# Expert stage: one PE progress semaphore replaces three, and the Vector engine's waits on the transposed activations are regrouped

A Trainium2 kernel in raw Bass, reviewed for correctness before it was run.

## The reference

~~~python
import math
import jax, jax.numpy as jnp
from jax import lax
import numpy as np
D_MODEL = 1024
BATCH = 1
SEQ = 2048
DEPTH = 1
MIX_WIDTH = D_MODEL
RG_WIDTH = MIX_WIDTH // 2
RG_BLOCKS = 8
RG_BLOCK = RG_WIDTH // RG_BLOCKS
CONV_WIDTH = 4
C_RG = 8.0
GLA_HEADS = 4
GLA_VAL = MIX_WIDTH - RG_WIDTH
GLA_KEY = GLA_VAL // 2
GLA_DK = GLA_KEY // GLA_HEADS
GLA_DV = GLA_VAL // GLA_HEADS
GATE_RANK = 16
GATE_NORM = 16.0
CHUNK = 64
IN_WIDTH = 2 * RG_WIDTH + 2 * GLA_KEY + 2 * GLA_VAL + GATE_RANK
N_GROUPS = 4
EXPERTS_PER_GROUP = 8
N_EXPERTS = N_GROUPS * EXPERTS_PER_GROUP
TOP_K = 2
D_EXPERT = D_MODEL
EXPERT_BLOCK = 128
EPS = 1e-6
kernel_name = "hymba_rglru_gla_hmoe_layer"
def rmsnorm(x, g):
    xf = x.astype(jnp.float32)
    y = xf * lax.rsqrt(jnp.mean(xf * xf, axis=-1, keepdims=True) + EPS)
    return (y * g.astype(jnp.float32)).astype(x.dtype)
def causal_depthwise_conv(x, w, b):
    c = x.shape[-1]
    y = lax.conv_general_dilated(
        x, w[:, None, :].astype(x.dtype), window_strides=(1,),
        padding=[(CONV_WIDTH - 1, 0)], dimension_numbers=("NWC", "WIO", "NWC"),
        feature_group_count=c)
    return y + b.astype(x.dtype)
def rg_lru(xc, w_a, b_a, w_x, b_x, lam):
    bsz, s, _ = xc.shape
    xf = xc.astype(jnp.float32)
    xh = xf.reshape(bsz, s, RG_BLOCKS, RG_BLOCK)
    r = jax.nn.sigmoid(jnp.einsum('bshi,hij->bshj', xh, w_a.astype(jnp.float32)) + b_a.astype(jnp.float32))
    i = jax.nn.sigmoid(jnp.einsum('bshi,hij->bshj', xh, w_x.astype(jnp.float32)) + b_x.astype(jnp.float32))
    r = r.reshape(bsz, s, RG_WIDTH)
    i = i.reshape(bsz, s, RG_WIDTH)
    log_a = -C_RG * r * jax.nn.softplus(-lam.astype(jnp.float32))
    a = jnp.exp(log_a)
    u = jnp.sqrt(-jnp.expm1(2.0 * log_a)) * (i * xf)
    def combine(e1, e2):
        a1, b1 = e1
        a2, b2 = e2
        return a1 * a2, a2 * b1 + b2
    _, h = lax.associative_scan(combine, (a, u), axis=1)
    return h
def gla_chunked(q, k, v, log_alpha):
    bsz, s, h, dk = q.shape
    dv = v.shape[-1]
    n = s // CHUNK
    def to_chunks(t):
        return t.reshape(bsz, n, CHUNK, h, t.shape[-1]).transpose(1, 0, 3, 2, 4)
    q, k, v, la = to_chunks(q * (dk ** -0.5)), to_chunks(k), to_chunks(v), to_chunks(log_alpha)
    b = jnp.cumsum(la, axis=3)
    b_last = b[:, :, :, -1:, :]
    q_s = q * jnp.exp(b)
    k_s = k * jnp.exp(-b)
    k_end = k * jnp.exp(b_last - b)
    decay = jnp.exp(b_last[:, :, :, 0, :])
    mask = jnp.tril(jnp.ones((CHUNK, CHUNK), dtype=bool))
    att = jnp.einsum('nbhid,nbhjd->nbhij', q_s, k_s)
    att = jnp.where(mask, att, 0.0)
    o_intra = jnp.einsum('nbhij,nbhje->nbhie', att, v)
    def step(state, inp):
        qc, kc, vc, dc = inp
        o = jnp.einsum('bhcd,bhde->bhce', qc, state)
        state = dc[..., None] * state + jnp.einsum('bhcd,bhce->bhde', kc, vc)
        return state, o
    s0 = jnp.zeros((bsz, h, dk, dv), jnp.float32)
    _, o_inter = lax.scan(step, s0, (q_s, k_end, v, decay))
    o = o_intra + o_inter
    return o.transpose(1, 0, 3, 2, 4).reshape(bsz, s, h, dv)
def mixer(hn, w_in, conv_w, conv_b, w_rg_a, b_rg_a, w_rg_x, b_rg_x, rg_lambda, rg_norm,
          w_alpha_up, b_alpha, gla_norm, w_out):
    bsz, s, _ = hn.shape
    proj = hn @ w_in.astype(hn.dtype)
    cuts = np.cumsum([RG_WIDTH, RG_WIDTH, GLA_KEY, GLA_KEY, GLA_VAL, GLA_VAL]).tolist()
    xr, yr, q, k, v, g, a_low = jnp.split(proj, cuts, axis=-1)
    xc = causal_depthwise_conv(xr, conv_w, conv_b)
    h_rg = rg_lru(xc, w_rg_a, b_rg_a, w_rg_x, b_rg_x, rg_lambda)
    y_rg = h_rg * jax.nn.gelu(yr.astype(jnp.float32))
    y_rg = rmsnorm(y_rg, rg_norm)
    gate_logits = a_low.astype(jnp.float32) @ w_alpha_up.astype(jnp.float32) + b_alpha.astype(jnp.float32)
    log_alpha = jax.nn.log_sigmoid(gate_logits) / GATE_NORM
    qh = q.astype(jnp.float32).reshape(bsz, s, GLA_HEADS, GLA_DK)
    kh = k.astype(jnp.float32).reshape(bsz, s, GLA_HEADS, GLA_DK)
    vh = v.astype(jnp.float32).reshape(bsz, s, GLA_HEADS, GLA_DV)
    lah = log_alpha.reshape(bsz, s, GLA_HEADS, GLA_DK)
    o = gla_chunked(qh, kh, vh, lah)
    o = rmsnorm(o, gla_norm) * jax.nn.silu(g.astype(jnp.float32).reshape(bsz, s, GLA_HEADS, GLA_DV))
    y_gla = o.reshape(bsz, s, GLA_VAL)
    y = jnp.concatenate([y_rg, y_gla], axis=-1).astype(hn.dtype)
    return y @ w_out.astype(hn.dtype)
def hierarchical_moe(hn, w_router_group, b_router_group, w_router_expert, b_router_expert,
                     w_exp_gate, w_exp_up, w_exp_down):
    bsz, s, d = hn.shape
    t = bsz * s
    xt = hn.reshape(t, d)
    pg = jax.nn.softmax((xt @ w_router_group.astype(xt.dtype)).astype(jnp.float32)
                        + b_router_group.astype(jnp.float32), axis=-1)
    g_idx = jnp.argmax(pg, axis=-1)
    g_w = jnp.max(pg, axis=-1)
    le = ((xt @ w_router_expert.astype(xt.dtype)).astype(jnp.float32)
          + b_router_expert.astype(jnp.float32)).reshape(t, N_GROUPS, EXPERTS_PER_GROUP)
    le = jnp.take_along_axis(le, g_idx[:, None, None], axis=1)[:, 0]
    pe = jax.nn.softmax(le, axis=-1)
    top_p, top_i = lax.top_k(pe, TOP_K)
    top_p = top_p / jnp.sum(top_p, axis=-1, keepdims=True)
    weights = g_w[:, None] * top_p
    experts = g_idx[:, None] * EXPERTS_PER_GROUP + top_i
    n_assign = t * TOP_K
    e_flat = experts.reshape(n_assign).astype(jnp.int32)
    w_flat = weights.reshape(n_assign)
    tok_flat = jnp.repeat(jnp.arange(t, dtype=jnp.int32), TOP_K)
    order = jnp.argsort(e_flat, stable=True)
    sorted_e = e_flat[order]
    counts = jnp.bincount(e_flat, length=N_EXPERTS).astype(jnp.int32)
    starts = jnp.cumsum(counts) - counts
    padded = ((counts + EXPERT_BLOCK - 1) // EXPERT_BLOCK) * EXPERT_BLOCK
    pends = jnp.cumsum(padded)
    pstarts = pends - padded
    rank = jnp.arange(n_assign, dtype=jnp.int32) - starts[sorted_e]
    dest = pstarts[sorted_e] + rank
    n_blocks = (n_assign + N_EXPERTS * (EXPERT_BLOCK - 1) + EXPERT_BLOCK - 1) // EXPERT_BLOCK
    cap = n_blocks * EXPERT_BLOCK
    slot_tok = jnp.zeros((cap,), jnp.int32).at[dest].set(tok_flat[order])
    slot_w = jnp.zeros((cap,), jnp.float32).at[dest].set(w_flat[order])
    block_start = jnp.arange(n_blocks, dtype=jnp.int32) * EXPERT_BLOCK
    block_e = jnp.clip(jnp.searchsorted(pends, block_start, side='right'), 0, N_EXPERTS - 1)
    xb = xt[slot_tok].reshape(n_blocks, EXPERT_BLOCK, d)
    def expert_block(args):
        xblk, e = args
        wg = w_exp_gate[e].astype(xblk.dtype)
        wu = w_exp_up[e].astype(xblk.dtype)
        wd = w_exp_down[e].astype(xblk.dtype)
        return (jax.nn.gelu(xblk @ wg) * (xblk @ wu)) @ wd
    yb = lax.map(expert_block, (xb, block_e)).reshape(cap, d)
    out = jnp.zeros((t, d), jnp.float32).at[slot_tok].add(yb.astype(jnp.float32) * slot_w[:, None])
    return out.astype(hn.dtype).reshape(bsz, s, d)
def setup_inputs(seed: int = 0) -> dict:
    key = jax.random.key(seed)
    ks = jax.random.split(key, 24)
    f32 = jnp.float32
    nrm = lambda k, shape, scale: jax.random.normal(k, shape, f32) * scale
    u = jax.random.uniform(ks[9], (DEPTH, RG_WIDTH), f32, minval=0.9, maxval=0.999)
    a0 = u ** (1.0 / C_RG)
    rg_lambda = jnp.log(a0) - jnp.log1p(-a0)
    return {
        "x": jax.random.normal(ks[0], (BATCH, SEQ, D_MODEL), f32),
        "norm_mix": 1.0 + nrm(ks[1], (DEPTH, D_MODEL), 0.02),
        "w_in": nrm(ks[2], (DEPTH, D_MODEL, IN_WIDTH), D_MODEL ** -0.5),
        "conv_w": nrm(ks[3], (DEPTH, CONV_WIDTH, RG_WIDTH), CONV_WIDTH ** -0.5),
        "conv_b": nrm(ks[4], (DEPTH, RG_WIDTH), 0.01),
        "w_rg_a": nrm(ks[5], (DEPTH, RG_BLOCKS, RG_BLOCK, RG_BLOCK), RG_BLOCK ** -0.5),
        "b_rg_a": nrm(ks[6], (DEPTH, RG_BLOCKS, RG_BLOCK), 0.01),
        "w_rg_x": nrm(ks[7], (DEPTH, RG_BLOCKS, RG_BLOCK, RG_BLOCK), RG_BLOCK ** -0.5),
        "b_rg_x": nrm(ks[8], (DEPTH, RG_BLOCKS, RG_BLOCK), 0.01),
        "rg_lambda": rg_lambda,
        "rg_norm": 1.0 + nrm(ks[10], (DEPTH, RG_WIDTH), 0.02),
        "w_alpha_up": nrm(ks[11], (DEPTH, GATE_RANK, GLA_KEY), GATE_RANK ** -0.5),
        "b_alpha": nrm(ks[12], (DEPTH, GLA_KEY), 0.01),
        "gla_norm": 1.0 + nrm(ks[13], (DEPTH, GLA_DV), 0.02),
        "w_out": nrm(ks[14], (DEPTH, MIX_WIDTH, D_MODEL), MIX_WIDTH ** -0.5),
        "norm_ffn": 1.0 + nrm(ks[15], (DEPTH, D_MODEL), 0.02),
        "w_router_group": nrm(ks[16], (DEPTH, D_MODEL, N_GROUPS), D_MODEL ** -0.5),
        "b_router_group": nrm(ks[17], (DEPTH, N_GROUPS), 0.01),
        "w_router_expert": nrm(ks[18], (DEPTH, D_MODEL, N_EXPERTS), D_MODEL ** -0.5),
        "b_router_expert": nrm(ks[19], (DEPTH, N_EXPERTS), 0.01),
        "w_exp_gate": nrm(ks[20], (DEPTH, N_EXPERTS, D_MODEL, D_EXPERT), D_MODEL ** -0.5),
        "w_exp_up": nrm(ks[21], (DEPTH, N_EXPERTS, D_MODEL, D_EXPERT), D_MODEL ** -0.5),
        "w_exp_down": nrm(ks[22], (DEPTH, N_EXPERTS, D_EXPERT, D_MODEL), D_EXPERT ** -0.5),
        "norm_final": 1.0 + nrm(ks[23], (D_MODEL,), 0.02),
    }
def reference(x, norm_mix, w_in, conv_w, conv_b, w_rg_a, b_rg_a, w_rg_x, b_rg_x, rg_lambda,
              rg_norm, w_alpha_up, b_alpha, gla_norm, w_out, norm_ffn, w_router_group,
              b_router_group, w_router_expert, b_router_expert, w_exp_gate, w_exp_up,
              w_exp_down, norm_final):
    h = x
    for l in range(DEPTH):
        hn = rmsnorm(h, norm_mix[l])
        h = h + mixer(hn, w_in[l], conv_w[l], conv_b[l], w_rg_a[l], b_rg_a[l], w_rg_x[l],
                      b_rg_x[l], rg_lambda[l], rg_norm[l], w_alpha_up[l], b_alpha[l],
                      gla_norm[l], w_out[l])
        hn = rmsnorm(h, norm_ffn[l])
        h = h + hierarchical_moe(hn, w_router_group[l], b_router_group[l], w_router_expert[l],
                                 b_router_expert[l], w_exp_gate[l], w_exp_up[l], w_exp_down[l])
    return rmsnorm(h, norm_final)
_drawn_inputs = setup_inputs
def setup_inputs(seed=0):
    import zlib
    import numpy as np
    out = dict(_drawn_inputs(seed))
    spreads = {}
    factors = {'b_rg_a': 33.571,
     'b_rg_x': 30.403,
     'b_alpha': 8.0,
     'gla_norm': 3.811,
     'b_router_group': 21.077,
     'b_router_expert': 12.573,
     'norm_final': 8.463,
     'rg_norm': 4.533,
     'norm_ffn': 3.444}
    for name, (base, spread) in spreads.items():
        noise = np.random.default_rng([zlib.crc32(name.encode()), seed]).standard_normal(out[name].shape)
        drawn = base * np.exp(spread * noise) if base else spread * noise
        out[name] = __import__('jax').numpy.asarray(drawn.astype(out[name].dtype))
    for name, factor in factors.items():
        out[name] = (out[name] * factor).astype(out[name].dtype)
    return out
~~~

## The kernel before

This version failed with a data race:

~~~text
PsumBankConflict: PSUM bank conflict (core 0): DVE READ(tp0) and the earlier Activation READ(tp0) both use PSUM bank 6, partitions 0-31, and nothing orders them: the earlier instruction is Activation instruction #442 and engine DVE is only synchronized with Activation instructions through #439. Two engines may not access one 2048-byte PSUM bank within the same 32-partition quadrant at the same time, reads included and whether or not their bytes overlap (here partitions 0-127 on Activation and 0-127 on DVE): the bank is one single-ported RAM per partition and the hardware does not arbitrate. On trn2 the NEFF runs to completion and NRT reports TRAINIUM_NC_ERROR_TYPE_PSUM_COLLISION (NRT_EXEC_COMPLETED_WITH_ERR, code 1004), a colliding read can return corrupted data and a colliding Activation or DVE write is mostly dropped; measured for every pairing of a PE write, an Activation read or write and a DVE read or write in one block, clean across quadrants and across banks. Order the two with a semaphore wait, or put them on different banks. (neuron-cc's scheduler fences such pairs, in a pass concourse does not run; Tile serializes the accesses to each PSUM bank.)
Prior Instruction I-3389 : ACT Activation out=[dt.float32r@xhi_set+384:[[1024, 128], [1, 128]]] in=[dt.float32@tp0_set+384:[[512, 128], [1, 128]], 0, dt.float32@nffn_set+3:[[8, 128], [1, 1]], 0] func=ActivationFunctionType.Copy  update:S[e_x_hi]++1
[cut]
~~~

Parts that the change does not touch are left out, as marked.

~~~python
from contextlib import ExitStack
import numpy as np
import concourse.bass as bass
from concourse import mybir
F32 = mybir.dt.float32
F32R = mybir.dt.float32r
I32 = mybir.dt.int32
U32 = mybir.dt.uint32
ALU = mybir.AluOpType
ACT = mybir.ActivationFunctionType
AX = mybir.AxisListType.X
P = 128
D = 1024
SEQ = 2048
KT = D // P
RG = 512
CT = RG // P
CONV = 4
HEADS = 4
DK = 64
DV = 128
HP = HEADS * DK // P
RANK = 16
CHUNK = 64
GT = 512
GROUPS = SEQ // GT
TT = GT // P
TILES = SEQ // P
NCH = GT // CHUNK
NG = 4
EPG = 8
NE = NG * EPG
NR = NG + NE
EPS = 1e-6
BLOCKS = (SEQ * 2 + NE * (P - 1) + P - 1) // P
SLOTS = (BLOCKS + 1) * P
GATE_NORM = 16.0
C_RG = 8.0
COL_X, COL_Y, COL_Q, COL_K, COL_V, COL_G, COL_A = 0, 512, 1024, 1280, 1536, 2048, 2560
IN_W = 2576
# ... lines 41 to 64 left out
RESULTS = ([(f"T{k}", "AV"[k % 2]) for k in range(KT)]
# ... lines 66 to 72 left out
           + [r for t in range(TT) for r in
              ([(f"O{t}{n}{h}", "V") for n in range(2) for h in "rg"]
               + ([(f"H{t-1}{q}", "AV"[q]) for q in range(2)] + [(f"R{t-1}", "V")] if t else []))]
           + [(f"H{TT-1}{q}", "AV"[q]) for q in range(2)] + [(f"R{TT-1}", "V")])
ORDER = [r for r, _ in RESULTS]
EMPTIED_BY = dict(RESULTS)
def build(nc, T, known):
# ... lines 80 to 83 left out
    h_dram = nc.dram_tensor("h_rows", (SEQ, D), F32, kind="Internal").ap()
    hn_dram = nc.dram_tensor("hn_rows", (SEQ, D), F32, kind="Internal").ap()
    slot_dram = nc.dram_tensor("slot_tok", (SLOTS, 1), I32, kind="Internal").ap()
    y_dram = nc.dram_tensor("y_rows", (BLOCKS * P, D), F32, kind="Internal").ap()
    with ExitStack() as ctx:
        def keep_sb(name, shape, dt=F32):
            return ctx.enter_context(nc.sbuf_tensor(name, shape, dt))
        def sem(name):
            return ctx.enter_context(nc.semaphore(name))
# ... lines 93 to 104 left out
def mixer(nc, T, known, tables, x_rows, w_in, h_dram, hn_dram, ident, ones, logits, nffn, sem):
    with ExitStack() as ctx:
        def sb(name, shape, dt=F32):
            return ctx.enter_context(nc.sbuf_tensor(name, shape, dt))
        def ps(name, shape, dt=F32):
            return ctx.enter_context(nc.psum_tensor(name, shape, dt))
# ... lines 111 to 176 left out
        S = {k: Steps(sem(f"m_steps_{k}"), known.get(k, {})) for k in "PAV"}
        PE_, A_, V_ = S["P"], S["A"], S["V"]
# ... lines 179 to 184 left out
        N_CONST = 15 + CONV + 4
# ... lines 186 to 252 left out
        def _(pool):
# ... lines 254 to 269 left out
            for k in range(KT):
                s = rgn[:, k:k + 1] if k < CT else glan[:]
                nc.gpsimd.tensor_scalar(wout[:, k], wout[:, k], s, None, ALU.mult).then_inc(wout_scaled, 1)
        @block.scalar
        def _(act):
            A = A_
# ... lines 276 to 293 left out
            with act.Fori(0, GROUPS) as g:
# ... lines 295 to 301 left out
                def kw_name(name):
                    return "e:" + name if EMPTIED_BY[name] == "A" else "a:" + name
                for i in range(2):
                    act.wait_ge(h_out[i], 64 * g)
# ... lines 306 to 354 left out
                for t in range(TT):
# ... lines 356 to 358 left out
                    for h in range(HEADS):
                        j = 32 + t * HEADS + h
                        nc.scalar.activation(junk[:, 0:DV] if h % 2 else junk[:, DV:2 * DV], ot[:, t, h * DV:(h + 1) * DV],
                                             ACT.Square, accum_out=stat[:, j:j + 1]).then_inc(*A.tick(f"os{t}{h}"))
                        own()
# ... lines 364 to 368 left out
                for t in range(TT + 1):
# ... lines 370 to 376 left out
                    if t:
# ... lines 378 to 380 left out
                        for k in range(4):
                            nc.scalar.activation(hn2T[:, k], big[i % 4][:, k * P:(k + 1) * P], ACT.Copy,
                                                 scale=nffn[:, k:k + 1]).then_inc(*A.tick(f"e:H{t-1}0" if k == 3 else None))
                tables["A"] = A.table()
        @block.vector
        def _(dve):
            V = V_
# ... lines 388 to 398 left out
            dve.wait_ge(*A_.before("p2"))
            nc.vector.tensor_scalar(sp[:, 1], lam[:], -1.0, 0.0, ALU.mult, ALU.max).then_inc(*V.tick())
            own()
            nc.vector.tensor_tensor(sp[:, 1], sp[:, 1], sp[:, 2], ALU.add).then_inc(*V.tick())
# ... lines 403 to 415 left out
            with dve.Fori(0, GROUPS) as g:
# ... lines 417 to 426 left out
                for c in range(CT):
# ... lines 428 to 430 left out
                    for j in range(1, CONV):
                        own()
                        nc.vector.scalar_tensor_tensor(xc[:, c], xr[:, c, j:j + GT], cw[:, c, j:j + 1], xc[:, c],
                                                       ALU.mult, ALU.add).then_inc(*V.tick(f"xc{c}" if j == CONV - 1 else None))
                own()
                nc.vector.tensor_copy(xr[:, :, 0:CONV - 1], xr[:, :, GT:GT + CONV - 1]).then_inc(*V.tick("halo"))
# ... lines 437 to 443 left out
                for c in range(HP):
                    own()
                    nc.vector.tensor_tensor_scan(bb[:, c], restart[:], z2[:, c], 0.0, ALU.mult, ALU.add).then_inc(*V.tick("b" if c == HP - 1 else None))
                def rg(c):
                    dve.wait_ge(*A_.at(f"th{c}", g))
# ... lines 449 to 472 left out
                for c in range(HP):
                    bc = bb[:, c].rearrange("p (n c) -> p n c", c=CHUNK)
                    nc.vector.tensor_tensor(z1[:, c].rearrange("p (n c) -> p n c", c=CHUNK),
                                            bc[:, :, CHUNK - 1:CHUNK].to_broadcast([P, NCH, CHUNK]), bc,
                                            ALU.subtract).then_inc(*V.tick("bend" if c else None))
                rg(1)
                dve.wait_ge(*A_.at("eend", g))
# ... lines 480 to 499 left out
                def keep(t):
# ... lines 501 to 503 left out
                    own()
                    dve.sem_inc(passed_v, 1)
                    nc.vector.copy_predicated(att[:, t % 2], keepm[:], attp[t % 2][:]).then_inc(*V.tick(f"keep{t}"))
                keep(0)
                for t in range(TT):
                    for ch in range(2):
# ... lines 510 to 514 left out
                        if ch == 1:
                            dve.wait_ge(*PE_.at(f"oc{t}", g))
                            own()
                        else:
                            own()
                        for c in range(HP):
                            nc.vector.scalar_tensor_tensor(st[:, (j + 1) % 2, c], st[:, j % 2, c], dc[:, c, j:j + 1],
                                                           kvp[:, ch, c], ALU.mult, ALU.add).then_inc(*V.tick(f"st{j+1}" if c else None))
                        if ch == 0 and t + 1 < TT:
                            keep(t + 1)
# ... lines 525 to 532 left out
                for t in range(TT):
                    for h in range(HEADS):
                        cs = slice(h * DV, (h + 1) * DV)
                        j = 64 + t * HEADS + h
                        nc.vector.scalar_tensor_tensor(ot[:, t, cs], ot[:, t, cs], stat[:, j:j + 1], sg[:, t, cs],
                                                       ALU.mult, ALU.mult).then_inc(*V.tick(f"on{t}" if h == HEADS - 1 else None))
                for t in range(TT + 1):
                    if t < TT:
# ... lines 541 to 558 left out
                    if t:
                        b = result(f"H{t-1}1")
                        for k in range(4):
                            nc.vector.tensor_scalar(hn2T[:, 4 + k], b[:, k * P:(k + 1) * P], nffn[:, 4 + k:5 + k], None,
                                                    ALU.mult).then_inc(*V.tick(f"e:H{t-1}1" if k == 3 else None))
                        b = result(f"R{t-1}")
                        if t < TT:
                            nc.vector.tensor_tensor(logits[:, bass.ds(g * TT + t - 1, 1), :], b[:, 0:NR].rearrange("p (a n) -> p a n", a=1),
                                                    rbias[:].rearrange("p (a n) -> p a n", a=1), ALU.add).then_inc(*V.tick(f"e:R{t-1}"))
                        else:
                            nc.vector.tensor_tensor(logits[:, bass.ds(g * TT + t - 1, 1), :], b[:, 0:NR].rearrange("p (a n) -> p a n", a=1),
                                                    rbias[:].rearrange("p (a n) -> p a n", a=1), ALU.add).then_inc(group_done, 1)
                tables["V"] = V.table()
        @block.tensor
        def _(pe):
            pe.wait_ge(consts_made, 8)
            pe.wait_ge(consts_in, 16 * N_CONST)
            with pe.Fori(0, GROUPS) as g:
                PE_.begin_loop(g)
                def bank(name):
                    i = ORDER.index(name)
                    if i >= 4:
                        E = A_ if EMPTIED_BY[ORDER[i - 4]] == "A" else V_
# ... lines 582 to 599 left out
                def tokens(n, t):
                    b = bank(f"{n}{t}")
                    pe.wait_ge(wvg_in, 32 * g + (16 if n == "V" else 32))
                    for k in range(KT):
                        m = nc.tensor.matmul(b[:], hnT[:, k, t * P:(t + 1) * P], wvg[:, k], start=(k == 0), stop=(k == KT - 1))
# ... lines 605 to 644 left out
                def rows_apart():
                    pe.wait_ge(*PE_.now())
                    pe.sem_inc(passed_p, 1)
                def scores(t):
                    if t >= 2:
                        pe.wait_ge(*V_.at(f"keep{t-2}", g))
                    else:
                        pe.wait_ge(*V_.at("ks", g))
                    for i, h in enumerate(by_rows):
# ... lines 654 to 675 left out
                def attend(t):
# ... lines 677 to 683 left out
                    for ch in range(2):
# ... lines 685 to 689 left out
                        for i, h in enumerate(by_rows):
# ... lines 691 to 695 left out
                            m = nc.tensor.matmul(op[tk, h * DV:(h + 1) * DV], qk[r, c, t * P + CHUNK * ch:t * P + CHUNK * (ch + 1)],
                                                 st[r, j % 2, c], start=False, stop=(ch == 1), skip_group_check=True)
                        PE_.marks[f"oc{t}" if ch == 0 else f"o{t}"] = PE_.n + 1
                        if ch == 1:
                            m.then_inc(*PE_.tick())
# ... lines 701 to 733 left out
                def router(t):
                    for q in range(2):
                        b = bank(f"H{t}{q}")
                        pe.wait_ge(*V_.at(f"hn{t}", g))
                        for k in range(4):
                            kk = 4 * q + k
                            m = nc.tensor.transpose(b[:, k * P:(k + 1) * P], hn2[t % 2][:, kk * P:(kk + 1) * P], ident[:])
                        m.then_inc(*PE_.tick(f"H{t}{q}"))
                    b = bank(f"R{t}")
# ... lines 743 to 754 left out
def route(nc, slot_dram, ident, ones, logits, dest, wts, btab, sem):
    with ExitStack() as ctx:
        def sb(name, shape, dt=F32):
            return ctx.enter_context(nc.sbuf_tensor(name, shape, dt))
# ... lines 759 to 788 left out
        rk = ctx.enter_context(nc.psum_tensor("rk", [P, TILES * NE], F32))
        tot = ctx.enter_context(nc.psum_tensor("tot", [P, TILES * NE], F32))
# ... lines 791 to 833 left out
        def _(dve):
            n = [0]
            def step(ins, signal=None):
                if signal is not None:
                    ins.then_inc(signal, 1)
                else:
                    n[0] += 1
                    ins.then_inc(dve_steps, 1)
# ... lines 842 to 848 left out
            e8 = [P, TILES, EPG]
            step(v.tensor_reduce(gm[:], gl, AX, ALU.max))
            step(v.tensor_tensor(gx[:], gl, bc(gm[:].unsqueeze(2), g4), ALU.subtract))
            step(v.tensor_scalar(gval[:], gx[:], 0.0, None, ALU.is_equal))
            step(v.tensor_tensor(gval[:], gval[:], bc(gdesc[:].unsqueeze(1), g4), ALU.mult))
            v.tensor_reduce(gw[:], gval[:], AX, ALU.max).then_inc(exp_in, 1)
            dve.wait_ge(exp_in, 1)
            step(v.tensor_tensor(goh[:], gval[:], bc(gw[:].unsqueeze(2), g4), ALU.is_equal))
# ... lines 857 to 863 left out
            for k in range(2):
                step(v.tensor_reduce(m12[:, k], le[:], AX, ALU.max))
                step(v.tensor_tensor(eval_[:], le[:], bc(m12[:, k].unsqueeze(2), e8), ALU.is_equal))
                step(v.tensor_tensor(eval_[:], eval_[:], bc(edesc[:].unsqueeze(1), e8), ALU.mult))
                step(v.tensor_reduce(mx[:], eval_[:], AX, ALU.max))
                step(v.tensor_tensor(oh[:, k], eval_[:], bc(mx[:].unsqueeze(2), e8), ALU.is_equal))
                if k == 0:
                    step(v.scalar_tensor_tensor(le[:], oh[:, 0], -3.0e38, le[:], ALU.mult, ALU.add))
            v.tensor_tensor(mx[:], m12[:, 1], m12[:, 0], ALU.subtract).then_inc(exp_in, 1)
            dve.wait_ge(exps, 2)
            step(v.tensor_scalar(m12[:, 0], mx[:], 1.0, None, ALU.add))
            step(v.reciprocal(m12[:, 0], m12[:, 0]))
            step(v.tensor_tensor(wts[:, :, 0], m12[:, 0], gw[:], ALU.mult))
            step(v.tensor_tensor(wts[:, :, 1], wts[:, :, 0], mx[:], ALU.mult))
            for k in range(2):
                for g in range(NG):
                    step(v.tensor_tensor(big_oh[:, k, :, g], oh[:, k], bc(goh[:, :, g:g + 1], e8), ALU.mult))
            b0 = big_oh[:, 0].rearrange("p t g e -> p t (g e)")
            b1 = big_oh[:, 1].rearrange("p t g e -> p t (g e)")
            v.tensor_tensor(both[:], b0, b1, ALU.add).then_inc(ohs_ready, 1)
            step(v.memset(carry[:, 0], 0.0))
            dve.wait_ge(counted, 2)
            tt = tot[:].rearrange("p (t e) -> p t e", e=NE)
            for t in range(TILES):
                step(v.tensor_tensor(carry[:, t + 1], tt[:, t], carry[:, t], ALU.add))
            step(v.tensor_tensor(rank[:], rk[:].rearrange("p (t e) -> p t e", e=NE), carry[:, 0:TILES], ALU.add))
            step(v.tensor_scalar(padded_i[:], carry[:, TILES], float(P - 1), None, ALU.add))
            step(v.tensor_scalar(padded_i[:], padded_i[:], 7, None, ALU.logical_shift_right))
            step(v.tensor_copy(padded[:], padded_i[:]))
            step(v.tensor_tensor_scan(pend[:], ones[:, 0:NE], padded[:], 0.0, ALU.mult, ALU.add))
            step(v.tensor_tensor(pstart[:], pend[:], padded[:], ALU.subtract))
            step(v.tensor_scalar(pstart[:], pstart[:], float(P), None, ALU.mult))
            step(v.tensor_tensor(rank[:], rank[:], bc(pstart[:].unsqueeze(1), [P, TILES, NE]), ALU.add))
            for k, b in enumerate((b0, b1)):
                step(v.tensor_tensor(prod[:], rank[:], b, ALU.mult))
                step(v.tensor_reduce(destf[:, :, k], prod[:], AX, ALU.add))
            v.tensor_copy(dest[:], destf[:]).then_inc(dest_ready, 1)
            step(v.tensor_tensor(cmp[:], bc(pend[:].unsqueeze(1), [P, BLOCKS + 1, NE]),
                                 bc(blk[:].unsqueeze(2), [P, BLOCKS + 1, NE]), ALU.is_le))
            step(v.memset(bef[:, 0:1], -1.0))
            step(v.tensor_reduce(bef[:, 1:], cmp[:], AX, ALU.add))
            step(v.tensor_scalar(btf[:, 0:BLOCKS + 1], bef[:, 1:], float(NE - 1), None, ALU.min))
            step(v.tensor_tensor(btf[:, BLOCKS + 1:2 * (BLOCKS + 1)], bef[:, 1:], bef[:, 0:BLOCKS + 1], ALU.not_equal))
            step(v.tensor_copy(btf[:, 2 * (BLOCKS + 1):], pend[:, NE - 1:NE]))
            step(v.tensor_copy(btab[:], btf[:]))
        @block.tensor
        def _(pe):
            pe.wait_ge(tables_made, 7)
            pe.wait_ge(ohs_ready, 1)
            b = both[:].rearrange("p t e -> p (t e)")
            nc.tensor.matmul(rk[:], earlier[:], b, start=True, stop=True).then_inc(counted, 1)
            nc.tensor.matmul(tot[:], ones[:], b, start=True, stop=True).then_inc(counted, 1)
def experts(nc, T, slot_dram, hn_dram, y_dram, ident, nffn, btab, sem):
    KU = 4
    UNITS = 12
    STAGE = 3
    UW = KU * 512
    with ExitStack() as ctx:
        def sb(name, shape, dt=F32):
            return ctx.enter_context(nc.sbuf_tensor(name, shape, dt))
        def ps(name, shape):
            return ctx.enter_context(nc.psum_tensor(name, shape, F32))
        raw = sb("raw", [P, UNITS, UW])
        whi = sb("whi", [P, STAGE, UW], F32R)
        wlo = sb("wlo", [P, STAGE, UW], F32R)
        xg = sb("xg", [P, D])
        idx = sb("idx", [P, 2], I32)
        xhi = sb("xhi", [P, KT, P], F32R)
        xlo = sb("xlo", [P, KT, P], F32R)
        hb = sb("hb", [P, D])
        hhi = sb("hhi", [P, KT, P], F32R)
        hlo = sb("hlo", [P, KT, P], F32R)
        ysb = sb("ysb", [P, D])
        gate = [ps(f"gate{n}", [P, 512]) for n in range(2)]
        up = [ps(f"up{n}", [P, 512]) for n in range(2)]
        yp = [ps(f"yp{n}", [P, 512]) for n in range(2)]
        tp = [ps(f"tp{n}", [P, 512]) for n in range(2)]
        w_in = [sem(f"e_w_in{u}") for u in range(UNITS)]
        hi_made = sem("e_hi_made")
        lo_made = sem("e_lo_made")
        unit_used = sem("e_unit_used")
        idx_in = sem("e_idx_in")
        rows_in = sem("e_rows_in")
        x_turned = sem("e_x_turned")
        x_hi = sem("e_x_hi")
        x_lo = sem("e_x_lo")
        half_done = sem("e_half_done")
        gelu_done = sem("e_gelu_done")
        h_done = sem("e_h_done")
        h_turned = sem("e_h_turned")
        h_hi = sem("e_h_hi")
        h_lo = sem("e_h_lo")
        y_done = sem("e_y_done")
        y_out_a = sem("e_y_copied_act")
        y_out_v = sem("e_y_copied_dve")
        y_stored = sem("e_y_stored")
        passed_g = sem("e_passed_g")
        passed_s = sem("e_passed_s")
        def unit(u):
            if u < 8:
                n, r = divmod(u, 4)
                return ("gate", "up")[r % 2], n, r // 2
            return "down", None, u - 8
        def unit_rows(u, e):
            kind, n, q = unit(u)
            if kind == "down":
                w = T["w_exp_down"][0].rearrange("e (k p) n -> e p k n", p=P)
                return w[bass.ds(e, 1), :, 2 * q:2 * q + 2, :].rearrange("e p k n -> p (e k) n")
            w = T["w_exp_" + kind][0].rearrange("e (k p) n -> e p k n", p=P)
            return w[bass.ds(e, 1), :, KU * q:KU * q + KU, n * 512:(n + 1) * 512].rearrange("e p k n -> p (e k) n")
        def count_of_blocks(eng):
            return eng.value_load(btab[0:1, 2 * (BLOCKS + 1):], min_val=1, max_val=BLOCKS)
        block = ctx.enter_context(nc.Block())
        @block.sync
        def _(sync):
            n_blocks = count_of_blocks(sync)
            def dst(u):
                kind = unit(u)[0]
                k = 2 if kind == "down" else KU
                return raw[:, u].rearrange("p (k n) -> p k n", k=k)
            first = sync.value_load(btab[0:1, 0:1], min_val=0, max_val=NE - 1)
            for u in range(UNITS):
                sync.dma_start(dst(u), unit_rows(u, first)).then_inc(w_in[u], 16)
            with sync.Fori(0, n_blocks) as b:
                e = sync.value_load(btab[0:1, bass.ds(b + 1, 1)], min_val=0, max_val=NE - 1)
                new = sync.value_load(btab[0:1, bass.ds(b + BLOCKS + 2, 1)], min_val=0, max_val=1)
                srcs = [unit_rows(u, e) for u in range(UNITS)]
                for u in range(UNITS):
                    sync.wait_ge(hi_made, UNITS * b + u + 1)
                    sync.wait_ge(lo_made, UNITS * b + u + 1)
                    sync.dma_start(dst(u), srcs[u], cond=new > 0).then_inc(w_in[u], 16)
            for u in range(UNITS):
                sync.wait_ge(w_in[u], 16 * (n_blocks + 1))
            sync.sem_inc(passed_s, 1)
        @block.gpsimd
        def _(pool):
            n_blocks = count_of_blocks(pool)
            def gather(b):
                nc.gpsimd.dma_start(idx[:, 0:1], slot_dram[bass.ds(b * P, P), :]).then_inc(idx_in, 16)
                pool.wait_ge(idx_in, 16 * (b + 1))
                pool.sem_inc(passed_g, 1)
                nc.gpsimd.indirect_dma_start(xg[:], None, hn_dram, bass.IndirectOffsetOnAxis(idx[:, 0:1], 0)).then_inc(rows_in, 16)
            gather(0)
            with pool.Fori(0, n_blocks) as b:
                pool.wait_ge(rows_in, 16 * (b + 1))
                pool.wait_ge(x_turned, 2 * (b + 1))
                gather(b + 1)
                pool.wait_ge(y_out_a, b + 1)
                pool.wait_ge(y_out_v, b + 1)
                nc.gpsimd.dma_start(y_dram[bass.ds(b * P, P), :], ysb[:]).then_inc(y_stored, 16)
            pool.wait_ge(rows_in, 16 * (n_blocks + 1))
            pool.wait_ge(y_stored, 16 * n_blocks)
        @block.scalar
        def _(act):
            n_blocks = count_of_blocks(act)
            def split(u, b):
                act.wait_ge(w_in[u], 16 * (b + 1))
                if u >= STAGE:
                    act.wait_ge(unit_used, UNITS * b + u + 1 - STAGE)
                else:
                    act.wait_ge(unit_used, UNITS * b + max(u + 1 - STAGE, 0))
                nc.scalar.activation(whi[:, u % STAGE], raw[:, u], ACT.Copy).then_inc(hi_made, 1)
            def x_parts(b):
                for q in range(2):
                    act.wait_ge(x_turned, 2 * b + q + 1)
                    for k in range(4):
                        kk = 4 * q + k
                        nc.scalar.activation(xhi[:, kk], tp[q][:, k * P:(k + 1) * P], ACT.Copy,
                                             scale=nffn[:, kk:kk + 1]).then_inc(x_hi, 1)
            def gelu(n, b):
                act.wait_ge(half_done, 2 * b + n + 1)
                act.wait_ge(h_turned, 2 * b)
                nc.scalar.activation(hb[:, n * 512:(n + 1) * 512], gate[n][:], ACT.Gelu_apprx_tanh).then_inc(gelu_done, 1)
            def h_part(n, b):
                act.wait_ge(h_turned, 2 * b + n + 1)
                nc.scalar.activation(hhi[:, 4 * n:4 * n + 4], tp[n][:].rearrange("p (k t) -> p k t", k=4), ACT.Copy).then_inc(h_hi, 1)
            x_parts(0)
            with act.Fori(0, n_blocks) as b:
                for u in range(8):
                    split(u, b)
                    if u == 5:
                        gelu(0, b)
                split(8, b)
                gelu(1, b)
                h_part(0, b)
                split(9, b)
                h_part(1, b)
                x_parts(b + 1)
                split(10, b)
                split(11, b)
                act.wait_ge(y_done, b + 1)
                act.wait_ge(y_stored, 16 * b)
                nc.scalar.activation(ysb[:, 0:512], yp[0][:], ACT.Copy).then_inc(y_out_a, 1)
        @block.vector
        def _(dve):
            n_blocks = count_of_blocks(dve)
            def split(u, b):
                dve.wait_ge(hi_made, UNITS * b + u + 1)
                nc.vector.tensor_tensor(wlo[:, u % STAGE], raw[:, u], whi[:, u % STAGE].bitcast(F32), ALU.subtract).then_inc(lo_made, 1)
            def x_parts(b):
                for q in range(2):
                    for k in range(4):
                        kk = 4 * q + k
                        dve.wait_ge(x_hi, KT * b + kk + 1)
                        nc.vector.scalar_tensor_tensor(xlo[:, kk], tp[q][:, k * P:(k + 1) * P], nffn[:, kk:kk + 1],
                                                       xhi[:, kk].bitcast(F32), ALU.mult, ALU.subtract).then_inc(x_lo, 1)
            def h_half(n, b):
                dve.wait_ge(gelu_done, 2 * b + n + 1)
                hs = hb[:, n * 512:(n + 1) * 512]
                nc.vector.tensor_tensor(hs, up[n][:], hs, ALU.mult).then_inc(h_done, 1)
            def h_part(n, b):
                dve.wait_ge(h_hi, 2 * b + n + 1)
                nc.vector.tensor_tensor(hlo[:, 4 * n:4 * n + 4], tp[n][:].rearrange("p (k t) -> p k t", k=4),
                                        hhi[:, 4 * n:4 * n + 4].bitcast(F32), ALU.subtract).then_inc(h_lo, 1)
            x_parts(0)
            with dve.Fori(0, n_blocks) as b:
                for u in range(8):
                    split(u, b)
                    if u == 5:
                        h_half(0, b)
                split(8, b)
                h_half(1, b)
                h_part(0, b)
                split(9, b)
                h_part(1, b)
                x_parts(b + 1)
                split(10, b)
                split(11, b)
                dve.wait_ge(y_done, b + 1)
                dve.wait_ge(y_stored, 16 * b)
                nc.vector.tensor_copy(ysb[:, 512:D], yp[1][:]).then_inc(y_out_v, 1)
        @block.tensor
        def _(pe):
            n_blocks = count_of_blocks(pe)
            def turn_x(b):
                pe.wait_ge(rows_in, 16 * (b + 1))
                for q in range(2):
                    if q == 0:
                        pe.wait_ge(h_lo, 2 * b)
                    for k in range(4):
                        kk = 4 * q + k
                        m = nc.tensor.transpose(tp[q][:, k * P:(k + 1) * P], xg[:, kk * P:(kk + 1) * P], ident[:])
                    m.then_inc(x_turned, 1)
            def turn_h(n, b):
                pe.wait_ge(h_done, 2 * b + n + 1)
                pe.wait_ge(x_lo, KT * (b + 1))
                for k in range(4):
                    m = nc.tensor.transpose(tp[n][:, k * P:(k + 1) * P], hb[:, (4 * n + k) * P:(4 * n + k + 1) * P], ident[:])
                m.then_inc(h_turned, 1)
            def three(out, ahi, alo, u, col, first, last):
                s = slice(col * 512, (col + 1) * 512)
                nc.tensor.matmul(out, ahi, whi[:, u % STAGE, s], start=first, stop=False)
                nc.tensor.matmul(out, ahi, wlo[:, u % STAGE, s], start=False, stop=False)
                return nc.tensor.matmul(out, alo, whi[:, u % STAGE, s], start=False, stop=last)
            def run_unit(u, b):
                kind, n, q = unit(u)
                pe.wait_ge(lo_made, UNITS * b + u + 1)
                if kind == "down":
                    if u == 8:
                        pe.wait_ge(y_out_a, b)
                        pe.wait_ge(y_out_v, b)
                    for k in range(2):
                        kk = 2 * q + k
                        for nn in range(2):
                            m = three(yp[nn][:], hhi[:, kk], hlo[:, kk], u, 2 * k + nn, kk == 0, kk == KT - 1)
                else:
                    out = (gate if kind == "gate" else up)[n]
                    for k in range(KU):
                        kk = KU * q + k
                        m = three(out[:], xhi[:, kk], xlo[:, kk], u, k, kk == 0, kk == KT - 1)
                return m
            turn_x(0)
            with pe.Fori(0, n_blocks) as b:
                pe.wait_ge(x_lo, KT * (b + 1))
                for u in range(UNITS):
                    if u == 8:
                        turn_h(0, b)
                        pe.wait_ge(h_lo, 2 * b + 1)
                    if u == 10:
                        pe.wait_ge(h_lo, 2 * b + 2)
                    m = run_unit(u, b)
                    m.then_inc(unit_used, 1)
                    if u == 3:
                        pe.nop().then_inc(half_done, 1)
                    if u == 7:
                        pe.nop().then_inc(half_done, 1)
                    if u == 8:
                        turn_h(1, b)
                    if u == 9:
                        turn_x(b + 1)
                pe.nop().then_inc(y_done, 1)
def combine(nc, T, h_dram, y_dram, out_rows, dest, wts, sem):
    BUF = 4
    with ExitStack() as ctx:
        def sb(name, shape, dt=F32):
            return ctx.enter_context(nc.sbuf_tensor(name, shape, dt))
        h = sb("c_h", [P, BUF, D])
        y = sb("c_y", [P, BUF, 2, D])
        o = sb("c_o", [P, BUF, D])
        nf = sb("c_nf", [P, D])
        stt = sb("c_st", [P, 4 * TILES])
        nf_in = sem("c_nf_in")
        h_in = [sem(f"c_h_in{i}") for i in range(BUF)]
        y_in = [sem(f"c_y_in{i}") for i in range(BUF)]
        out_st = [sem(f"c_out{i}") for i in range(BUF)]
        dve_steps = sem("c_dve_steps")
        sq_done = sem("c_sq_done")
        rt_done = sem("c_rt_done")
        PER = 6
        block = ctx.enter_context(nc.Block())
        @block.sync
        def _(sync):
            sync.dma_start(nf[:], T["norm_final"].rearrange("(a d) -> a d", a=1).partition_broadcast(P)).then_inc(nf_in, 16)
            for t in range(TILES):
                if t >= BUF:
                    sync.wait_ge(dve_steps, PER * (t - BUF + 1))
                sync.dma_start(h[:, t % BUF], h_dram[t * P:(t + 1) * P, :]).then_inc(h_in[t % BUF], 16)
        @block.gpsimd
        def _(pool):
            for t in range(TILES):
                if t >= BUF:
                    pool.wait_ge(dve_steps, PER * (t - BUF + 1))
                for k in range(2):
                    nc.gpsimd.indirect_dma_start(y[:, t % BUF, k], None, y_dram,
                                                 bass.IndirectOffsetOnAxis(dest[:, t, k:k + 1], 0)).then_inc(y_in[t % BUF], 16)
        @block.scalar
        def _(act):
            for t in range(TILES):
                i = t % BUF
                act.wait_ge(dve_steps, PER * t + 2)
                nc.scalar.activation(y[:, i, 0], h[:, i], ACT.Square, accum_out=stt[:, t:t + 1]).then_inc(sq_done, 1)
                act.wait_ge(dve_steps, PER * t + 3)
                nc.scalar.activation(stt[:, 2 * TILES + t:2 * TILES + t + 1], stt[:, TILES + t:TILES + t + 1], ACT.Sqrt).then_inc(rt_done, 1)
                act.wait_ge(dve_steps, PER * t + PER)
                act.dma_start(out_rows[t * P:(t + 1) * P, :], o[:, i]).then_inc(out_st[i], 16)
            for i in range(BUF):
                act.wait_ge(out_st[i], 16 * (TILES // BUF))
        @block.vector
        def _(dve):
            dve.wait_ge(nf_in, 16)
            n = 0
            def step(ins):
                nonlocal n
                n += 1
                ins.then_inc(dve_steps, 1)
                dve.wait_ge(dve_steps, n)
            for t in range(TILES):
                i = t % BUF
                c = lambda q: stt[:, q * TILES + t:q * TILES + t + 1]
                dve.wait_ge(h_in[i], 16 * (t // BUF + 1))
                dve.wait_ge(y_in[i], 32 * (t // BUF + 1))
                for k in range(2):
                    step(nc.vector.scalar_tensor_tensor(h[:, i], y[:, i, k], wts[:, t, k:k + 1], h[:, i], ALU.mult, ALU.add))
                dve.wait_ge(sq_done, t + 1)
                step(nc.vector.tensor_scalar(c(1), c(0), 1.0 / D, EPS, ALU.mult, ALU.add))
                dve.wait_ge(rt_done, t + 1)
                step(nc.vector.reciprocal(c(3), c(2)))
                if t >= BUF:
                    dve.wait_ge(out_st[i], 16 * (t // BUF))
                step(nc.vector.memset(stt[:, 0:0 + 1], 0.0) if False else nc.vector.tensor_scalar(c(1), c(3), 1.0, None, ALU.mult))
                step(nc.vector.scalar_tensor_tensor(o[:, i], h[:, i], c(1), nf[:], ALU.mult, ALU.mult))
_INS = ["x", "norm_mix", "w_in", "conv_w", "conv_b", "w_rg_a", "b_rg_a", "w_rg_x", "b_rg_x", "rg_lambda",
        "rg_norm", "w_alpha_up", "b_alpha", "gla_norm", "w_out", "norm_ffn", "w_router_group",
        "b_router_group", "w_router_expert", "b_router_expert", "w_exp_gate", "w_exp_up", "w_exp_down",
        "norm_final"]
def _program(arrays, known):
    import concourse.bacc as bacc
    nc = bacc.Bacc("TRN2", target_bir_lowering=False, num_devices=1)
    T = {n: nc.dram_tensor(f"in_{n}", a.shape, mybir.dt.from_np(a.dtype), kind="ExternalInput").ap()
         for n, a in arrays.items()}
    T["out"] = nc.dram_tensor("out_0", (1, SEQ, D), F32, kind="ExternalOutput").ap()
# ... lines 1235 to 1243 left out
~~~

## The change

In the expert stage ScalarE and VectorE both read the transposed activations from the same PSUM banks, so VectorE now waits until ScalarE has finished all four reads of a bank before it starts its own. The separate `unit_used`, `half_done` and `y_done` semaphores become one counter, `stage_free`, seeded with the three staging slots and raised by the last matmul of every weight unit. Every consumer of PE results (weight staging, GELU, output copies) waits for an exact count of finished units, so the trailing nops on PE are no longer needed.

~~~diff
--- before.py
+++ after.py
@@ -940,21 +940,19 @@
         tp = [ps(f"tp{n}", [P, 512]) for n in range(2)]
         w_in = [sem(f"e_w_in{u}") for u in range(UNITS)]
         hi_made = sem("e_hi_made")
         lo_made = sem("e_lo_made")
-        unit_used = sem("e_unit_used")
+        stage_free = sem("e_stage_free")
         idx_in = sem("e_idx_in")
         rows_in = sem("e_rows_in")
         x_turned = sem("e_x_turned")
         x_hi = sem("e_x_hi")
         x_lo = sem("e_x_lo")
-        half_done = sem("e_half_done")
         gelu_done = sem("e_gelu_done")
         h_done = sem("e_h_done")
         h_turned = sem("e_h_turned")
         h_hi = sem("e_h_hi")
         h_lo = sem("e_h_lo")
-        y_done = sem("e_y_done")
         y_out_a = sem("e_y_copied_act")
         y_out_v = sem("e_y_copied_dve")
         y_stored = sem("e_y_stored")
         passed_g = sem("e_passed_g")
@@ -1017,12 +1015,9 @@
         def _(act):
             n_blocks = count_of_blocks(act)
             def split(u, b):
                 act.wait_ge(w_in[u], 16 * (b + 1))
-                if u >= STAGE:
-                    act.wait_ge(unit_used, UNITS * b + u + 1 - STAGE)
-                else:
-                    act.wait_ge(unit_used, UNITS * b + max(u + 1 - STAGE, 0))
+                act.wait_ge(stage_free, UNITS * b + u + 1)
                 nc.scalar.activation(whi[:, u % STAGE], raw[:, u], ACT.Copy).then_inc(hi_made, 1)
             def x_parts(b):
                 for q in range(2):
                     act.wait_ge(x_turned, 2 * b + q + 1)
@@ -1030,9 +1025,9 @@
                         kk = 4 * q + k
                         nc.scalar.activation(xhi[:, kk], tp[q][:, k * P:(k + 1) * P], ACT.Copy,
                                              scale=nffn[:, kk:kk + 1]).then_inc(x_hi, 1)
             def gelu(n, b):
-                act.wait_ge(half_done, 2 * b + n + 1)
+                act.wait_ge(stage_free, STAGE + UNITS * b + 4 * (n + 1))
                 act.wait_ge(h_turned, 2 * b)
                 nc.scalar.activation(hb[:, n * 512:(n + 1) * 512], gate[n][:], ACT.Gelu_apprx_tanh).then_inc(gelu_done, 1)
             def h_part(n, b):
                 act.wait_ge(h_turned, 2 * b + n + 1)
@@ -1050,9 +1045,9 @@
                 h_part(1, b)
                 x_parts(b + 1)
                 split(10, b)
                 split(11, b)
-                act.wait_ge(y_done, b + 1)
+                act.wait_ge(stage_free, STAGE + UNITS * (b + 1))
                 act.wait_ge(y_stored, 16 * b)
                 nc.scalar.activation(ysb[:, 0:512], yp[0][:], ACT.Copy).then_inc(y_out_a, 1)
         @block.vector
         def _(dve):
@@ -1063,9 +1058,9 @@
             def x_parts(b):
                 for q in range(2):
                     for k in range(4):
                         kk = 4 * q + k
-                        dve.wait_ge(x_hi, KT * b + kk + 1)
+                        dve.wait_ge(x_hi, KT * b + 4 * (q + 1))
                         nc.vector.scalar_tensor_tensor(xlo[:, kk], tp[q][:, k * P:(k + 1) * P], nffn[:, kk:kk + 1],
                                                        xhi[:, kk].bitcast(F32), ALU.mult, ALU.subtract).then_inc(x_lo, 1)
             def h_half(n, b):
                 dve.wait_ge(gelu_done, 2 * b + n + 1)
@@ -1088,9 +1083,9 @@
                 h_part(1, b)
                 x_parts(b + 1)
                 split(10, b)
                 split(11, b)
-                dve.wait_ge(y_done, b + 1)
+                dve.wait_ge(stage_free, STAGE + UNITS * (b + 1))
                 dve.wait_ge(y_stored, 16 * b)
                 nc.vector.tensor_copy(ysb[:, 512:D], yp[1][:]).then_inc(y_out_v, 1)
         @block.tensor
         def _(pe):
@@ -1131,8 +1126,9 @@
                     for k in range(KU):
                         kk = KU * q + k
                         m = three(out[:], xhi[:, kk], xlo[:, kk], u, k, kk == 0, kk == KT - 1)
                 return m
+            pe.sem_inc(stage_free, STAGE)
             turn_x(0)
             with pe.Fori(0, n_blocks) as b:
                 pe.wait_ge(x_lo, KT * (b + 1))
                 for u in range(UNITS):
@@ -1141,18 +1137,13 @@
                         pe.wait_ge(h_lo, 2 * b + 1)
                     if u == 10:
                         pe.wait_ge(h_lo, 2 * b + 2)
                     m = run_unit(u, b)
-                    m.then_inc(unit_used, 1)
-                    if u == 3:
-                        pe.nop().then_inc(half_done, 1)
-                    if u == 7:
-                        pe.nop().then_inc(half_done, 1)
+                    m.then_inc(stage_free, 1)
                     if u == 8:
                         turn_h(1, b)
                     if u == 9:
                         turn_x(b + 1)
-                pe.nop().then_inc(y_done, 1)
 def combine(nc, T, h_dram, y_dram, out_rows, dest, wts, sem):
     BUF = 4
     with ExitStack() as ctx:
         def sb(name, shape, dt=F32):
~~~

## The check

The check is the build for the chip, then a run in the instruction-level simulator with its race detector on. The run must end, and the outputs must be finite and agree with the reference within bounds. The ways it can end:

A. it passes
B. a data race: two accesses to the same memory (SBUF, PSUM or DRAM) that nothing orders, a PSUM bank conflict among them
C. a semaphore race: a wait that different increments can meet, or an increment or clear that is not ordered with a wait and can change what the wait sees
D. deadlock or hang: instructions wait on each other for ever, whether the build finds the cycle, the simulator stops, or the run times out
E. NaN or inf turns up in an output or on the way
F. wrong values: finite, but they differ from the reference by more than the check allows
G. a read of memory that was never written or still holds another tile's data, or an access out of bounds
H. the build refuses the kernel: no space, an operand or instruction that the hardware rules do not allow, or a check of the builder such as low-precision accumulation
I. the chip stops the program with an error

## The review, before the run

**Banks tp0 and tp1 (the reported fault).** Per block the order is `turn_x`, ACT reads, DVE reads, `turn_h`, ACT read, DVE read.
- DVE now waits `x_hi >= KT*b + 4*(q+1)`. ACT ticks eight times a block, four per bank, so 8b+4 means all four tp0 reads are done and 8b+8 covers tp1. ACT reading tp1 while DVE reads tp0 uses different banks.
- ACT returns to tp0 in `h_part(0, b)` after `h_turned`. PE's `turn_h` first waited `x_lo >= KT*(b+1)`.
- DVE's `h_part` waits `h_hi`, one read each. `turn_x(b+1)` waits `h_lo >= 2*(b+1)` before either bank is rewritten.

**Other banks.**
- gate is read only by ACT, up only by DVE, yp0 only by ACT and yp1 only by DVE.
- PE rewrites gate and up a block later, after `turn_h` waited `h_done`, which follows `gelu_done`. It rewrites yp only after `y_out_a >= b` and `y_out_v >= b`.

**`stage_free` counts.** The value is 3 plus finished units, and PE is the only incrementer, in program order.
- `split(u, b)` waits 12b+u+1, so units through 12b+u-3 are finished. Since 12 is a multiple of 3, that unit last held slot `u % STAGE`. DVE's `wlo` write inherits this through `hi_made`.
- `gelu(0)` waits 3+12b+4, so units 0–3 (gate0, up0) are complete. `gelu(1)` waits for units 0–7.
- The output copies wait 3+12(b+1), so unit 11 is complete.
- The first three waits (1, 2, 3) are met by `pe.sem_inc(stage_free, STAGE)`, placed ahead of every PE matmul in this block.
- The Trainium skill's PSUM page says an increment on a trailing nop does not signal matmul completion. The increments now ride on the matmul itself, which is stronger than before.

**Deadlock, one trip.**
- ACT `split(8)` needs units 0–5, and `gelu(1)` needs units 0–7. PE's unit 7 needs only `split(7)`.
- `turn_h(0)` needs `h_half(0)`, which DVE runs after `split(5)`. `h_part(0)` releases unit 8, then `turn_h(1)`.
- Unit 9 needs `split(9)`, which ACT issues after `h_part(0)`. `turn_x(b+1)` needs `h_part(1)`, and its rows come from `gather(b+1)`, issued before Pool's `y_out` waits.
- `x_parts(b+1)` comes before `split(10)` on both engines, and PE transposes before unit 10. No cycle appears.

**SBUF reuse.**
- xhi/xlo for b+1 are written after `h_turned >= 2b+2`, issued after unit 8, so units 0–7 have read the old values.
- hhi/hlo are rewritten only after the next block's `turn_h`.
- hb is held by `h_turned >= 2*b`.
- raw is held by `hi_made` and `lo_made`, ysb by `y_stored >= 16*b`, and xg by `x_turned`.

**Tail.** The extra block `n_blocks` is gathered, transposed and split but never multiplied. `SLOTS` has room for it, and Sync and Pool wait out their DMAs.

**Combine (unchanged).** Six DVE steps a tile match `PER = 6`. The `y[:, i, 0]` scratch write is ordered before the next gather through `sq_done` and `dve_steps`. `out_st` protects `o`.

**Numerics.** hi·hi + hi·lo + lo·hi drops only lo·lo. Column offsets `2*k+nn` and `k` match the raw layouts. Tanh GELU matches the reference default. Route choices depend on mixer code that is mostly not shown.

**Build.** `STAGE + UNITS * b` puts an integer on the left of a register expression, and `sem_inc` takes 3 where visible calls use 1. Both look ordinary, and the number of waits per instruction is unchanged.

**Least trusted place.** The previous run reported its race in `x_parts`, so much of the `Fori` body and `combine` may never have run under the detector in this form. Next comes the seed increment, which shares a semaphore with engine increments; program order on PE closes that one.

A 0.72, B 0.08, C 0.04, D 0.03, E 0.01, F 0.06, G 0.01, H 0.04, I 0.01

Forecast: A.

## The result

The version passed the check.

## Why

**The reported conflict.** The earlier run names an Activation read at `tp0_set+384` with scale `nffn_set+3`. That is `kk = 3` of `x_parts`. VectorE was synchronized "only ... through #439", three instructions earlier, which counts back to `kk = 0`. The old wait, `dve.wait_ge(x_hi, KT * b + kk + 1)`, let VectorE read chunk 0 of tp0 while ScalarE could still read chunk 3 of the same bank.

The new line is `dve.wait_ge(x_hi, KT * b + 4 * (q + 1))`. ScalarE raises `x_hi` eight times a block, four per bank, so 8b+4 covers all reads of tp0 and 8b+8 all reads of tp1. While VectorE reads tp0, ScalarE may, of these two banks, read only tp1. Dropping the `+ 1` would make the first wait 8b, which the earlier blocks' ticks already meet, and the conflict would return.

**The other uses of tp0 and tp1.** `turn_h` waits for `x_lo, KT * (b + 1)`, so both readers have left before PE writes. ScalarE's `h_part` follows `h_turned`, and VectorE's follows `h_hi`. `turn_x(b + 1)` waits for `h_lo` at 2(b+1). Each of the other six PSUM tensors has one reading engine.

**The new counter.** `stage_free` equals 3 plus finished units.
- `split(u, b)` waits for 12b+u+1, so units up to 12b+u-3 are done. That unit is the last occupant of slot `u % STAGE`. The old code waited for 12b at u = 0, 1 and 2; the new one is looser at u = 0 and 1, but still exact.
- `gelu` waits for 3+12b+4(n+1). Without `STAGE`, its own wait would ask only for unit 0 of block b when n = 0; `split(5, b)` ahead of it already asks for units 0 to 2, which complete gate0, but VectorE could then read up0 while unit 3 accumulates there. When n = 1, `split(8, b)` ahead of it asks for units 0 to 5, and ScalarE could read gate1 while unit 6 accumulates there.
- The output copies wait for 3+12(b+1). Without `STAGE`, nine units of the block would be enough, and yp0 and yp1 could be read in the middle of a sum.

**The seed.** `pe.sem_inc(stage_free, STAGE)` must come before any unit. With no seed, `split(0, 0)` waits for 1, while unit 0 waits for `lo_made`, which follows that split: a deadlock. With a seed of 4, a slot could be overwritten while PE still reads it. As written, unit 0 cannot raise the counter until `split(0, 0)` has passed, and only the seed can release that wait. The seed and the matmul increments therefore cannot be confused.

**Where the increments sit.** `m.then_inc(stage_free, 1)` rides on the unit's last matmul. The removed `half_done` and `y_done` sat on `pe.nop()`, which the Trainium skill's PSUM page says does not signal that the matmul has completed.

**How far the pass reaches.** The 4096 assignments fill at least 32 blocks of 128, so the loop reaches its steady state and the wrap from unit 11 to unit 0 recurs.

**What stays open.** The earlier run stopped at one report. Whether the detector would also have flagged the nop increments, or whether the `x_hi` change alone would have passed, is not run. The broken variants above are not run either. How close the values came to the bounds is not shown.

## On a chip

The detector's bank rule is the one the Trainium skill's PSUM page reports as measured on silicon, so the ordering fix should carry over; this version was not run on a chip. The numerics remain open: the routing picks winners by comparison, so a near tie could go the other way. Nothing shown gives the chip's accuracy for the split `F32R` matmuls.

## The review in hindsight

The forecast was right. Two counts decided it: "8b+4 means all four tp0 reads are done and 8b+8 covers tp1", and the reading of `stage_free` as 3 plus finished units, applied to every wait. The walk through one trip then closed the deadlock question, including the order of `x_parts(b + 1)` before `split(10)`.

One reason is thinner than it should be. On the seed the review says "program order on PE closes that one". The firmer argument is a chain of waits: unit 0 needs `lo_made`, which needs `split(0, 0)`, which only the seed can release. That holds without any claim about how a sequencer increment and an engine increment are timed.

The review also did not use the numbers in the earlier report. #439 against #442 is chunk 0 against chunk 3 of one bank, which confirms directly that the regrouped wait covers the reported pair.

## What to carry to other kernels

When two engines read one PSUM bank within the same 32-partition quadrant, order them by the whole bank and not by the column slice each reads: reads collide with reads, and a wait for each slice leaves the later slices open. When several progress semaphores are merged into one seeded counter, write the counter as seed plus finished units and recompute every wait from it, because a seed forgotten in a wait lowers that wait by exactly that many units, and an earlier wait on the same engine may hide part of the shift. Put the increment on the last matmul that produces the data, not on a nop after it.
